# A change to a kernel

A Trainium2 kernel in raw Bass. Each change is traced through the code before it is run; then its result is given, and at the end why.

## The inputs

From the reference program:

~~~python
D_MODEL = 1024
BATCH = 1
SEQ = 128
DEPTH = 2
DEC_BATCH = 1
DEC_SEQ = 128
PAST_LEN = 128
GRID_W = 64
HEAD_DIM = 64
ROPE_THETA = 10000.0
ROPE_FREQS = HEAD_DIM // 4
Q_BLOCK = 128
RMS_EPS = 1e-6
N_EVEN = (DEPTH + 1) // 2
N_ODD = DEPTH // 2
A_Q_HEADS = 8
A_KV_HEADS = 2
A_GROUP = A_Q_HEADS // A_KV_HEADS
B_HEADS = 4
B_V_DIM = 2 * HEAD_DIM
A_Q_W = A_Q_HEADS * HEAD_DIM
A_KV_W = A_KV_HEADS * HEAD_DIM
B_QK_W = B_HEADS * 2 * HEAD_DIM
B_V_W = B_HEADS * B_V_DIM
AB_IN = A_Q_W + 2 * A_KV_W + 2 * B_QK_W + B_V_W
AB_OUT = A_Q_W + B_V_W
AB_SPLITS = (A_Q_W, A_Q_W + A_KV_W, A_Q_W + 2 * A_KV_W, A_Q_W + 2 * A_KV_W + B_QK_W,
             A_Q_W + 2 * A_KV_W + 2 * B_QK_W)
C_HEADS = 16
C_WIDTH = C_HEADS * HEAD_DIM
NA_ROWS = 8
NA_COLS = 16
N_EXPERTS = 16
N_GROUPS = 4
EXPERTS_PER_GROUP = N_EXPERTS // N_GROUPS
TOP_K = 2
D_EXPERT = 1024
kernel_name = 'hybrid_diffusion_prefix_step'
F32 = jnp.float32
~~~

The reference program's inputs, by name, type and shape:

~~~text
x_prompt: float32 [1, 128, 1024]
x_sample: float32 [1, 128, 1024]
cache_a_k: float32 [1, 1, 128, 2, 64]
cache_a_v: float32 [1, 1, 128, 2, 64]
cache_b_k: float32 [1, 1, 128, 4, 2, 64]
cache_b_v: float32 [1, 1, 128, 4, 128]
cache_c_k: float32 [1, 1, 128, 16, 64]
cache_c_v: float32 [1, 1, 128, 16, 64]
c: float32 [1, 1024]
c_ctx: float32 [1024]
w_mod: float32 [2, 1024, 6144]
b_mod: float32 [2, 6144]
norm_mix: float32 [2, 1024]
norm_ffn: float32 [2, 1024]
w_in_ab: float32 [1, 1024, 2304]
w_out_ab: float32 [1, 1024, 1024]
a_q_norm: float32 [1, 64]
a_k_norm: float32 [1, 64]
b_q_norm: float32 [1, 64]
b_k_norm: float32 [1, 64]
lam_q1: float32 [1, 64]
lam_k1: float32 [1, 64]
lam_q2: float32 [1, 64]
lam_k2: float32 [1, 64]
b_subln: float32 [1, 128]
w_in_c: float32 [1, 1024, 3072]
w_out_c: float32 [1, 1024, 1024]
c_q_norm: float32 [1, 64]
c_k_norm: float32 [1, 64]
c_rpb: float32 [1, 16, 15, 31]
w_router: float32 [1024, 16]
b_router: float32 [16]
w_gate: float32 [2, 16, 1024, 1024]
w_up: float32 [2, 16, 1024, 1024]
w_down: float32 [2, 16, 1024, 1024]
~~~

## The kernel

This version passes the check below. Parts that the changes do not touch are left out, as marked.

~~~python
import numpy as np
import concourse.bass as bass
from concourse import mybir
from contextlib import ExitStack
F32 = mybir.dt.float32
I32 = mybir.dt.int32
ALU = mybir.AluOpType
ACT = mybir.ActivationFunctionType
AX = mybir.AxisListType
D = 1024
P = 128
DC = D // P
TT = 2
LAYERS = 2
HD = 64
GRID_W = 64
# ... lines 17 to 21 left out
NE, NG, EG = 16, 4, 4
NA_COLS = 16
# ... lines 24 to 26 left out
SLOTS = 6
CAP = 64
ROUNDS_MAX = TT * P // CAP
PAIRS = NE // 2
# ... lines 31 to 33 left out
OUTSIDE = AHEAD + 2
# ... lines 35 to 38 left out
for _name, _n in (("ident", P), ("mhalf", HD),
                  ("upper", P), ("ones", P), ("iota", CAP), ("selg", 8),
                  ("neg", P), ("low4", 16), ("cos", HD), ("ssin", HD), ("thr", ROUNDS_MAX - 1),
                  ("before", ROUNDS_MAX * NE)):
# ... lines 43 to 46 left out
def constants():
# ... lines 48 to 61 left out
    first = np.clip(col - NA_COLS // 2, 0, GRID_W - NA_COLS)
    inside = (col[None, :] >= first[:, None]) & (col[None, :] < first[:, None] + NA_COLS)
# ... lines 64 to 72 left out
    block("before")[:] = -1.0 - CAP * np.repeat(np.arange(ROUNDS_MAX), NE)[None, :]
# ... lines 74 to 89 left out
FILL = {
    0: {"front": [("in", 0, 1), ("hT", 0, 0), ("in", 1, 1), ("in", 2, 1), ("in", 3, 1)],
        "head": [("mod", 0, 1, 0), ("in", 4, 1), ("mod", 0, 1, 1), ("in", 0, 0), ("mod", 0, 1, 2), ("in", 1, 0)],
        "keys": [("mod", 0, 1, 3), ("in", 2, 0)],
        "scores": [("in", 3, 0)],
        0: [("in", 4, 0), ("modT", 1), ("mod", 0, 2, 0)],
        1: [("T", 0), ("mod", 0, 2, 1), ("mod", 0, 2, 2), ("mod", 0, 2, 3)],
        2: [("modT", 2), ("mod", 1, 0, 0), ("mod", 1, 0, 1)],
        3: [("mod", 1, 0, 2), ("oT", 1), ("mod", 1, 0, 3)],
        4: [("wo", 0, 1), ("nextT", 0)],
        5: [("wo", 1, 1)],
# ... lines 101 to 107 stand in the diff
        "keys": [("in", 0, 0), ("in", 1, 0)],
        "scores": [("in", 2, 0), ("in", 3, 0)],
        0: [("in", 4, 0)],
        1: [("T", 0), ("mod", 1, 2, 0), ("in", 5, 0)],
        2: [("mod", 1, 2, 1)],
        3: [("mod", 1, 2, 2)],
        4: [("wo", 0, 1)],
# ... lines 115 to 121 stand in the diff
    if kind == "mod":
        return []
    if kind == "in":
        return [("qkv", l) + rest]
    if kind == "nextT":
        return [("modT", 1) + rest]
    if kind == "T":
        return [("T", l, rest[0], i) for i in range(2 + K_JOBS[l, rest[0]])]
    if kind == "hT":
        return [("hT", l) + rest + (h,) for h in range(2)]
    if kind == "xT":
        return [("xT", l, h) for h in range(2)]
# ... lines 134 to 140 stand in the diff
def dense_units(l):
    inputs, out = [("in", l, u) for u in range(IN_UNITS[l])], [("out", l, u) for u in range(2)]
    mods = lambda l, g: [("mod", l, g, k) for k in range(4)]
    if l == 0:
        return mods(0, 0) + inputs + mods(0, 1) + mods(0, 2) + mods(1, 0) + out + mods(1, 1)
    scales = mods(1, 2)
# ... lines 147 to 149 left out
def released(l):
    order = [("mod", 0, 0, k) for k in range(4)] if l == 0 else []
    for point in points(l):
        for item in FILL[l].get(point, []):
            if item[0] == "mod":
                order.append(item)
            elif item[0] in ("in", "wo") and item[2] == 0:
                order.append(("in" if item[0] == "in" else "out", l, item[1]))
    return order
EMPTIED_BY = {"vecT": "dve", "bT": "dve", "modT": "dve", "T": "act", "S": "act", "PT": "act",
              "O": "dve", "oT": "act", "wo": "dve", "hk": "act", "rc": "dve", "pos": "dve", "count": "dve"}
# ... lines 161 to 167 left out
def psum_jobs():
    names = [("vecT",), ("bT",)]
    for l in range(LAYERS):
        def add(*items):
            for item in items:
                names.extend(banks_of(l, item))
        add(("hT", 0, 1))
        if l == 0:
            add(("modT", 0))
# ... lines 177 to 192 left out
    def engine(name):
        kind = name[0]
        if kind == "hT":
            return "act" if name[2:4] == (1, 0) else ("act", "dve")[name[4]]
        if kind == "xT":
            return ("act", "dve")[name[2]]
        if kind == "rt":
# ... lines 200 to 205 left out
def build(nc, a):
    ctx = ExitStack()
    with ctx:
        def sb(name, shape, dt=F32):
            return ctx.enter_context(nc.sbuf_tensor(name, shape, dt))
        def sem(name):
            return ctx.enter_context(nc.semaphore(name))
        ring = [sb(f"ring{i}", [P, DC, UC]) for i in range(SLOTS)]
# ... lines 214 to 217 left out
        hT = sb("hT", [P, DC, TT * P])
# ... lines 219 to 227 left out
        cond = sb("cond", [P, DC, 32])
        modc = sb("modc", [P, LAYERS, 4, TT, DC])
# ... lines 230 to 233 left out
        wr = sb("wr", [P, DC, NE])
        br = sb("br", [P, NE])
        rc = sb("rc", [P, NE])
        lg = sb("lg", [P, NE])
# ... lines 238 to 242 left out
        sco = sb("sco", [P, TT, NE])
        sel = sb("sel", [P, TT, NE])
        cmp = sb("cmp", [P, 128])
        cmq = sb("cmq", [P, 128])
        top = sb("top", [P, TT, NE])
        gsum = sb("gsum", [P, TT * NG])
        chosen = sb("chosen", [P, TT, NE])
        gate = sb("gate", [P, TT, NE])
# ... lines 251 to 253 left out
        wr0 = cmq[:, :].rearrange("p (c e) -> p c e", c=DC)
        rounds = sb("rounds", [P, 1], I32)
        slot_of = sb("slot_of", [P, TT, NE])
        SLOT_COLS = ROUNDS_MAX * NE + 2
        slot_t = sb("slot_t", [P, TT, SLOT_COLS])
        gate_t = sb("gate_t", [P, TT, SLOT_COLS])
        bank = [ctx.enter_context(nc.psum_tensor(f"bank{i}", [P, 512], F32)) for i in range(8)]
        sums_bank = bank[0]
# ... lines 262 to 274 left out
        in_gbuf = gbuf[:, :, :].rearrange("p c n -> p (c n)").rearrange("p (c n) -> p c n", c=DC)
# ... lines 276 to 291 left out
        hT_flat = hT[:, :, :].rearrange("p c n -> p (c n)")
# ... lines 293 to 303 left out
        filled = sem("bank_filled")
        emptied = {"act": sem("bank_emptied_act"), "dve": sem("bank_emptied_dve")}
        last_mod = [sem(f"last_first_mod_loaded{r}") for r in range(2)]
        dense_ld = [sem(f"dense_loaded{i}") for i in range(SLOTS)]
        moe_used = [sem(f"moe_used{l}") for l in range(LAYERS)]
        moe_ld = [[sem(f"moe_loaded{l}_{i}") for i in range(SLOTS)] for l in range(LAYERS)]
        last_ld = [[sem(f"last_loaded{l}_{i}") for i in range(len(LAST_PIECES))] for l in range(LAYERS)]
        ahead_ld = [[sem(f"ahead_loaded{l}_{e}") for e in range(2)] for l in range(LAYERS)]
        ld_first, ld_const, ld_vec, ld_gb, ld_small, ld_router = (
            sem(n) for n in ("ld_first_const", "ld_const", "ld_vec", "ld_gate_bias", "ld_small", "ld_router"))
        ld_x = [sem(f"ld_x{t}") for t in range(TT)]
        ld_cache = [sem(f"ld_cache{l}") for l in range(LAYERS)]
        ld_bias = sem("ld_bias")
        turns = sem("turns")
        gbuf_unit_loaded = sem("gbuf_unit_loaded")
        out_kv = [sem(f"out_kv{l}") for l in range(LAYERS)]
        out_y = sem("out_y")
        cleared = sem("cleared")
        sig_ready, cond_ready, lam_dot, lam_exp, lam_ready = (
            sem(n) for n in ("sig_ready", "cond_ready", "lam_dot", "lam_exp", "lam_ready"))
        gate_spread = [sem(f"gate_spread{t}") for t in range(TT)]
        gates_out = sem("gates_out")
        gate_rows = nc.dram_tensor("gate_rows", (LAYERS, TT, D), F32, kind="Internal").ap()
        copies, bias_copied = nc.dram_tensor("bias_copies", (16, 3, 64, 32), F32, kind="Internal").ap(), sem("bias_copied")
# ... lines 328 to 333 stand in the diff
        max_ready, shared, o_ready = (sem(n) for n in ("max_ready", "probs_shared", "o_ready"))
        prompt_scored = sem("prompt_scored")
        router_scaled = sem("router_scaled")
        logit_max, mask_ready, rounds_ready = (sem(n) for n in ("logit_max", "mask_ready", "rounds_ready"))
        dve_step = sem("dve_step")
        M = [{n: sem(f"{n}{l}") for n in (
# ... lines 340 to 351 left out
            powers["norm", l, 1, 1], powers["norm", l, 1, 0] = ss[:, 1:2], ss[:, 0:1]
        jobs = [j for j in psum_jobs() if j]
        number = {name: k for k, (name, _) in enumerate(jobs)}
        engine_of = dict(jobs)
        done_at, seen = {}, {"act": 0, "dve": 0}
        for name, eng in jobs:
# ... lines 358 to 363 stand in the diff
            if j is None:
                after_loop.update(range(k, k + 7))
            else:
                k += 1
        units = ring_units(0) + ring_units(1)
        N0 = len(ring_units(0))
        mods_used = {u: i + 1 for i, u in enumerate(u for l in range(LAYERS) for u in released(l) if u[0] == "mod")}
# ... lines 371 to 373 left out
        for l in range(LAYERS):
            first = list(range(SLOTS)) if l == 0 else [MOE_RING[0][(i - OUTSIDE) % SLOTS] for i in range(SLOTS)]
            mine = ring_units(l)
            assert sorted(mine) == sorted(free_order[l])
            for i, u in enumerate(mine):
                place[u] = first[i] if i < SLOTS else place[free_order[l][i - SLOTS]]
# ... lines 380 to 394 left out
        def fill(name):
            return number[name] + 1
# ... lines 397 to 400 left out
        def read_at(unit):
            if unit[0] == "mod":
                l, group, k = unit[1:]
                return mod_used, mods_used[unit]
            kind, l, u = unit
            return filled, fill({"in": ("qkv", l, u, 0), "out": ("wo", l, u, 0)}[kind])
        def emptied_by(name):
            return emptied[engine_of[name]], done_at[name]
        def last_bank(t, u):
            return bank[2 + 2 * t + u]
        def bank_of(name):
            return bank[1 + (number[name] + SHIFT) % 7]
# ... lines 413 to 428 left out
        def _(sp):
            def load(g):
                u, slot = units[g], dense_slot(g)
                if u[0] == "mod":
                    l, group, k = u[1:]
                    src = a["w_mod"][l].rearrange("(p r) n -> p r n", r=8)[:, 2 * k:2 * k + 2, GC * group:GC * (group + 1)]
# ... lines 435 to 437 left out
            def experts(l):
# ... lines 439 to 486 left out
                sp.wait_ge(filled, fill(("S", l) + turn(l, TURNS - 1) + (1,)))
                load_ahead(0)
                load_kept(0, 3)
                sp.wait_ge(filled, fill(("wo", l, 1, 1)))
                load_ahead(1)
                sp.wait_ge(*emptied_by(("wo", l, 1, 1)))
                load_kept(1, 0)
                if l == 0:
                    sp.wait_ge(filled, fill(("oT", 0, 0)))
                load_kept(1, 3, 0)
                sp.wait_ge(filled, fill(last_value))
# ... lines 498 to 500 left out
                for k in range(free, SLOTS):
                    load_first(k)
                    if k == free + 1:
                        sp.wait_ge(filled, fill(("wo", l, 1, 0)))
                        load_kept(0, 1)
                        sp.wait_ge(*emptied_by(("wo", l, 1, 0)))
                        load_kept(1, 1)
                sp.wait_ge(filled, fill(("hT", l, 1, 0, 1)))
                load_kept(1, 2)
                sp.wait_ge(gates_taken, 3 + l)
                sp.wait_ge(filled, fill(("modT", 1, 1 + l)))
# ... lines 512 to 565 left out
        def _(pool):
# ... lines 567 to 576 left out
            pool.wait_ge(filled, fill(("qkv", 0, 1, 1)))
# ... lines 578 to 600 left out
            def spread_gates(l):
# ... lines 602 to 604 left out
                if l == 1:
                    pool.wait_ge(x_ready, 8)
                    pool.wait_ge(filled, fill(("S", 1) + turn(1, BATCHES - 1) + (1,)))
# ... lines 608 to 611 left out
            for l in range(LAYERS):
                if l == 1:
                    power("norm", 1, 0, 1)
                    power("norm", 1, 0, 0)
                    pool.wait_ge(filled, fill(("qkv", 1, 1, 1)))
# ... lines 617 to 626 left out
                pool.wait_ge(*emptied_by(("qkv", l, IN_UNITS[l] - 1, 0)))
# ... lines 628 to 643 left out
        def _(pe):
            order = iter(range(len(jobs)))
            def bank_free(name):
                k = number[name]
                assert k == next(order), name
                if k >= 7 and k not in after_loop:
                    pe.wait_ge(*emptied_by(jobs[k - 7][0]))
                return bank_of(name)
# ... lines 652 to 656 left out
            def transposes(name, parts):
                b = bank_free(name)
                for i, src in enumerate(parts):
                    ins = pe.transpose(b[:, i * P:(i + 1) * P], src, K("ident"))
                ins.then_inc(filled, 1)
            def mod(l, group, k):
                halves = (l, group, k) == (0, 0, 3)
# ... lines 664 to 669 stand in the diff
                            norm(0, 0, 1)
                            keep_busy(3, bank[5])
                        pe.wait_ge(last_mod[r], 16)
                    for j in range(4):
                        rows, cols = slice(32 * j, 32 * j + 32), w[:, r, :]
                        if 2 * group + j // 2 in (2, 5):
                            out, cols = sums_bank[rows, :], cols[:, UC * j:UC * (j + 1)]
                        else:
                            out = sums_bank[rows, :].rearrange("m (p c) -> m p c", c=4)
# ... lines 679 to 682 left out
            def mod_transposed(l, group):
                pe.wait_ge(mod_emptied, 3 * l + group + 1)
                if (l, group) == (0, 0):
                    keep_busy(1)
                b = bank_free(("modT", l, group))
# ... lines 688 to 690 left out
            def norm(l, kind, t):
                pe.wait_ge(xn_ready, 4 * l + 2 * kind + 2 - t)
                for h in range(2):
                    transposes(("hT", l, kind, t, h), [channels(xn(kind, t), 4 * h + i) for i in range(4)])
                if (l, kind, t) == (1, 1, 0):
                    keep_busy(5)
            def keep_busy(times, where=sums_bank):
                for _ in range(times):
                    pe.matmul(where[:, 0:P], K("ident"), K("ident"), start=True, stop=True)
            def project(l, u, t):
                if ("in", l, u) == APART:
                    pe.wait_ge(gbuf_unit_loaded, 16)
                    w = in_gbuf
                else:
# ... lines 705 to 714 stand in the diff
                b = bank_free(("wo", l, u, t))
                pe.wait_ge(*emptied_by(("O", l, t, ORDER[l][-1])))
                if l == 0:
                    pe.wait_ge(*emptied_by(("oT", 0, t)))
                for c in range(DC):
                    ins = pe.matmul(b[:, :], oT(l, t, c), w[:, c, :], start=c == 0, stop=c == DC - 1)
# ... lines 721 to 741 left out
            def scores(l, j):
                t, b = turn(l, j)
                if j % BATCHES == 0:
                    for i in range(2 + K_JOBS[l, t]):
                        pe.wait_ge(*emptied_by(("T", l, t, i)))
                nk = P * (1 + t)
                banks = [bank_free(("S", l, t, b, e)) for e in range(2)]
# ... lines 749 to 765 left out
            def values(l, j):
                t, b = turn(l, j)
                X, pt = qkv[t], PTs[:, j % 2]
                ob = bank_free(("O", l, t, b))
                for k in range(pt_jobs(l, t, b)):
                    pe.wait_ge(*emptied_by(("PT", l, t, b, k)))
                if j % BATCHES == 0:
                    pe.wait_ge(*emptied_by(("qkv", l, IN_UNITS[l] - 1, t)))
# ... lines 774 to 781 left out
                elif l == 0:
# ... lines 783 to 796 left out
            def logits(l, t):
                if t == 0:
                    pe.wait_ge(router_scaled, l + 1)
                pe.wait_ge(ld_router, 32)
                b = bank_free(("rt", l, t))
                for c in range(DC):
                    if c % 4 == 0:
# ... lines 804 to 822 stand in the diff
                    transposes(("xT", l, h), [channels(x[:, 0, :], 4 * h + i) for i in range(4)])
                if l == 1:
                    pe.wait_ge(mod_emptied, 6)
                    keep_busy(2)
            def positions(l):
                pe.wait_ge(ld_const, 16)
                if l == 1:
                    keep_busy(2)
                pe.wait_ge(mask_ready, l + 1)
                b = bank_free(("pos", l))
# ... lines 833 to 835 left out
                b = bank_free(("count", l))
                pe.matmul(b[:, 0:16], K("ones"), chosen[:, 0, :], start=True, stop=False)
                pe.matmul(b[:, 0:16], K("ones"), chosen[:, 1, :], start=False, stop=True).then_inc(filled, 1)
            def meanwhile(l, point):
                job = {"in": project, "modT": mod_transposed, "wo": out_project, "rt": logits, "hk": token_rows,
                       "oT": outputs_transposed, "hT": norm, "T": heads_transposed, "pos": positions}
                for item in FILL[l].get(point, []):
                    if item[0] == "mod":
                        mod(*item[1:])
                    elif item[0] == "nextT":
                        mod_transposed(1, item[1])
                    elif item[0] in ("rc", "xT"):
                        {"rc": shift_logits, "xT": rows_transposed}[item[0]](l)
# ... lines 849 to 864 left out
            def experts(l):
                m = M[l]
                def gather(n, halves=(0, 1)):
                    first = isinstance(n, int) and n == 0
                    pe.wait_ge(m["picked"], n + 1)
                    for h in halves:
                        if not first:
                            pe.wait_ge(m["gate_taken"], 2 * n + h - 1)
                        for c in range(4):
                            for t in range(TT):
                                at = (4 * h + c) * P
                                ins = pe.matmul(bank[2 if first and h else h][:, c * P:(c + 1) * P], htok(t)[:, at:at + P], pick[:, t, :],
# ... lines 877 to 884 left out
                def product(n, k, banks, lhs, ready, half_done=None):
# ... lines 886 to 891 left out
                    for e in range(2):
                        if apart:
                            pe.wait_ge(m[f"kept_loaded{e}"], 128)
                        elif kept:
# ... lines 896 to 938 left out
                        pe.matmul(bank[4 + 2 * t + u][:, :], K("selg")[:, i:i + 1].to_broadcast([P, P]), gates[:, l, :],
                                  start=True, stop=True).then_inc(m["gates_spread"], 1)
                def last_scatter():
                    for t in (1, 0):
                        for h in range(2):
                            pe.wait_ge(m["yd_gated"], 3 - 2 * t + h)
# ... lines 945 to 951 stand in the diff
                        ins = pe.transpose(bank[4 + h][:, c * P:(c + 1) * P], quarter(hid, h, c), K("ident"))
                    ins.then_inc(m["ht_done"], 1)
                last = number["modT", 1, 1] if l == 0 else number["count", 1]
                before, behind = ([jobs[k][0] for k in range(last - 6, last + 1) if (bank_of(jobs[k][0]) is bank[1]) == first] for first in (True, False))
                pe.wait_ge(*emptied_by(before[0]))
                for t in range(TT):
                    for h in range(2):
                        pe.wait_ge(*emptied_by(("hk", l, t, h)))
                pe.sem_inc(moe_used[l], SLOTS + OUTSIDE)
                def pair(n, final=False):
                    product(n, 0, (0, 1), hgT, m["hg_ready"])
                    if isinstance(n, int) and n == 0:
                        for name in behind:
                            pe.wait_ge(*emptied_by(name))
# ... lines 966 to 999 left out
                keep_busy(3 if l else 2)
# ... lines 1001 to 1011 left out
            for name, rows in ((("vecT",), vecs), (("bT",), bvec)):
                n, b = rows.shape[0], bank_free(name)
                for c in range(DC):
                    ins = pe.transpose(b[:, c * n:(c + 1) * n], channels(rows, c), K("ident")[0:n, 0:n])
                ins.then_inc(filled, 1)
            pe.wait_ge(cond_ready, 1)
            for k in range(4):
                mod(0, 0, k)
# ... lines 1020 to 1026 stand in the diff
                attention(l)
                experts(l)
        @block.scalar
        def _(act):
            for row, src in ((0, a["c_ctx"]), (1, a["c"]), (2, a["norm_mix"]), (4, a["norm_ffn"])):
                n = 2 if row >= 2 else 1
# ... lines 1033 to 1036 left out
            def mod(l, group):
                g = 3 * l + group
                act.wait_ge(mod_used, 4 * g + 4)
                if g:
                    act.wait_ge(filled, fill(("modT",) + divmod(g - 1, 3)))
                    act.wait_ge(gates_taken, 2 * l + max(group - 1, 0))
                act.activation(m4[:, :], sums_bank[:, :], ACT.Copy).then_inc(mod_emptied, 1)
# ... lines 1044 to 1050 left out
                                       accum_out=ss[:, at:at + 1]).then_inc(half_squares if u == 0 else ssq_ready, 1)
                    return
                act.wait_ge(*((ld_x[t], 16) if done == 0 else (x_ready, done - 2 * t)))
                act.activation(xn(kind, t), x[:, t, :], ACT.Square, accum_out=ss[:, t:t + 1]).then_inc(ssq_ready, 1)
            def modulate(l, kind, t):
                act.wait_ge(mod_ready, 2 * l + kind + 1)
# ... lines 1057 to 1062 stand in the diff
                        act.wait_ge(filled, fill(name))
                    ins = act.activation(hT[:, c, t * P:(t + 1) * P], bank_of(name)[:, c % 4 * P:(c % 4 + 1) * P], ACT.Identity,
                                         bias=modc[:, l, 2 * kind, t, c:c + 1], scale=modc[:, l, 2 * kind + 1, t, c:c + 1])
                ins.then_inc(emptied["act"], 1)
            def rows_transposed(l):
                name = ("xT", l, 0)
                act.wait_ge(filled, fill(name))
                act.activation(hT[:, 0:4, 0:P], bank_of(name)[:, :].rearrange("p (c q) -> p c q", c=4), ACT.Copy).then_inc(emptied["act"], 1)
            def router(l, t):
                act.wait_ge(logit_max, TT * l + 2 - t)
                ins = act.activation(sco[:, t, :], bank_of(("rt", l, 1))[:, 0:NE] if t else lg[:, :], ACT.Exp, bias=st2[:, t:t + 1],
                                     accum_out=st2[:, 2 + t:3 + t])
                ins.then_inc(emptied["act"] if t else prompt_scored, 1)
            def token_rows(l, t):
                act.wait_ge(out_kv[l], 64 if l == 0 else 32)
                for h in range(2):
                    name = ("hk", l, t, h)
                    act.wait_ge(filled, fill(name))
                    act.activation(htok(t)[:, h * UC:(h + 1) * UC], bank_of(name)[:, :], ACT.Copy).then_inc(emptied["act"], 1)
            def project(l, u, t):
                name, n, m = ("qkv", l, u, t), unit_cols(("in", l, u)), squared_cols(l, u)
                b = bank_of(name)
                act.wait_ge(filled, fill(name))
# ... lines 1086 to 1090 left out
                else:
                    ins.then_inc(emptied["act"], 1)
            def heads_transposed(l, t):
                own = P * t
                for i in range(2 + K_JOBS[l, t]):
                    name = ("T", l, t, i)
                    act.wait_ge(filled, fill(name))
                    src = bank_of(name)[:, :].rearrange("p (c q) -> p c q", c=4)
                    if i < 2:
                        dst = QT[:, 4 * i:4 * i + 4, :]
                    elif l == 1:
                        at = 0 if i >= 4 else own
                        dst = KT[:, 4 * (i % 2):4 * (i % 2) + 4, at:at + P]
                    elif i == 2:
                        for kv in range(2):
                            for half in range(2):
                                ins = act.activation(KT[64 * half:64 * half + 64, kv, 0:own + P],
                                                     bank_of(name)[64 * kv:64 * kv + 64, 0:own + P], ACT.Copy)
                        ins.then_inc(emptied["act"], 1)
# ... lines 1110 to 1113 left out
                    act.activation(dst, src, ACT.Copy).then_inc(emptied["act"], 1)
            def exps(l, j):
# ... lines 1116 to 1118 left out
                if j >= 2:
                    pt, pb = turn(l, j - 2)
                    act.wait_ge(filled, fill(("PT", l, pt, pb, pt_jobs(l, pt, pb) - 1)))
                for e in range(2):
                    for i in range(2):
                        h = 2 * e + i
                        ins = act.activation(PR[:, j % 2, h, 0:nk], bank_of(("S", l, t, b, e))[:, i * nk:(i + 1) * nk], ACT.Exp,
                                             bias=nm[:, j % 2, h:h + 1], scale=SCALE, accum_out=rs[:, j % 2, h:h + 1])
                    ins.then_inc(emptied["act"], 1)
            def probs_transposed(l, j):
# ... lines 1129 to 1131 left out
                for k in range(pt_jobs(l, t, b)):
                    name = ("PT", l, t, b, k)
                    act.wait_ge(filled, fill(name))
                    act.activation(PTs[:, j % 2, k * per:(k + 1) * per, :],
                                   bank_of(name)[:, 0:per * P].rearrange("p (c q) -> p c q", c=per),
                                   ACT.Copy).then_inc(emptied["act"], 1)
            def outputs_transposed(l, t):
                act.wait_ge(filled, fill(("oT", 0, t)))
                act.activation(oT(0, t, 4, 4), bank_of(("oT", 0, t))[:, :], ACT.Copy).then_inc(emptied["act"], 1)
            def meanwhile(l, point):
                for item in FILL[l].get(point, []):
                    if item[0] == "in" and engine_of[("qkv", l) + item[1:]] == "act" or item[0] == "in" and squared_cols(l, item[1]):
                        project(l, *item[1:])
                    elif item[0] == "mod" and item[3] == 3:
                        mod(*item[1:3])
                    elif item[0] in ("oT", "hT", "T"):
                        {"oT": outputs_transposed, "hT": modulate, "T": heads_transposed}[item[0]](l, *item[1:])
# ... lines 1149 to 1164 left out
            def experts(l):
                m = M[l]
                def gathered(n):
                    for h in range(2):
                        act.wait_ge(m["gathered"], 2 * n + h + 1)
                        first = isinstance(n, int) and n == 0
                        act.activation(hgT[:, 4 * h:4 * h + 4, :], bank[2 if first and h else h][:, :].rearrange("p (c s) -> p c s", c=4),
# ... lines 1172 to 1207 left out
            act.wait_ge(*emptied_by(("vecT",)))
            act.activation(sig[:, :], vT[:, 0:16], ACT.Sigmoid).then_inc(sig_ready, 1)
            for l in range(LAYERS):
                norm(l, 0, 1)
                if l == 0:
                    mod(0, 0)
                modulate(l, 0, 1)
                norm(l, 0, 0)
                meanwhile(l, "front")
                if l == 0:
                    act.wait_ge(lam_dot, 1)
# ... lines 1219 to 1228 stand in the diff
                    mod(1, 1)
                token_rows(l, 0)
                experts(l)
        @block.vector
        def _(dve):
            steps = [0]
# ... lines 1235 to 1243 left out
            def mod(l, group):
                name = ("modT", l, group)
                dve.wait_ge(filled, fill(name))
                columns = bank_of(name)[:, :].rearrange("p (c j s) -> p s j c", c=4, j=4)[:, 0:TT, :, :]
                shaped = [v for v in (2 * group, 2 * group + 1) if v not in (2, 5)]
# ... lines 1249 to 1253 left out
                ins.then_inc(emptied["dve"], 1)
                for v in (2, 5):
                    if v // 2 == group:
# ... lines 1257 to 1265 left out
                if group != 1:
                    dve.wait_ge(*emptied_by(name))
                    dst, g0 = modc[:, l, 1 if group == 0 else 3, :, :], 16 + 8 * group + 8 * l
                    dve.scalar_tensor_tensor(out=dst, in0=dst, scalar=1.0, in1=vT[:, g0:g0 + 8].unsqueeze(1).to_broadcast([P, TT, DC]),
                                             op0=ALU.add, op1=ALU.mult).then_inc(mod_ready, 1)
                if group == 2:
                    dve.wait_ge(mod_ready, 2 * l + 2)
                    dve.wait_ge(ld_router, 32)
                    dve.tensor_tensor(wr0, wr[:, :, :], modc[:, l, 3, 0, :].unsqueeze(2).to_broadcast([P, DC, NE]), ALU.mult).then_inc(router_scaled, 1)
# ... lines 1275 to 1283 left out
                ask(("norm", l, kind, t), D)
            def normed_rows(l, kind, t):
                taken(("norm", l, kind, t))
                dve.tensor_scalar(xn(kind, t), x[:, t, :], ss[:, t:t + 1], None, ALU.mult).then_inc(xn_ready, 1)
            def modulate(l, kind, t):
                dve.wait_ge(mod_ready, 2 * l + kind + 1)
# ... lines 1290 to 1303 stand in the diff
            def largest_logit(l, t):
# ... lines 1305 to 1311 stand in the diff
                then(dve.tensor_reduce(st2[:, t:t + 1], bank_of(name)[:, 0:NE] if t else lg[:, :], AX.X, ALU.max))
                dve.tensor_scalar(st2[:, t:t + 1], st2[:, t:t + 1], -1.0, None, ALU.mult).then_inc(logit_max, 1)
            def project(l, u, t):
                name, n, m = ("qkv", l, u, t), unit_cols(("in", l, u)), squared_cols(l, u)
                if m:
                    dve.wait_ge(squares, squares_of(name))
                    at = 32 * t + u * (UC // HD)
                    dve.tensor_reduce(hss[:, at:at + m // HD], bank_of(name)[:, 0:m].rearrange("p (h d) -> p h d", d=HD),
                                      AX.X, ALU.add).then_inc(emptied["dve"], 1)
                elif t == 1:
                    dve.wait_ge(filled, fill(name))
                    dve.tensor_copy(qkv[1][:, u * UC:u * UC + n], bank_of(name)[:, 0:n]).then_inc(emptied["dve"], 1)
            def heads_of(t, lo, n):
                return qkv[t][:, lo:lo + n * HD].rearrange("p (h d) -> p h d", d=HD)
            def qk_asked(l, t):
                dve.wait_ge(*emptied_by(("qkv", l, 3, t)))
# ... lines 1328 to 1364 left out
            def maxima(l, j):
                t, b = turn(l, j)
                nk = P * (1 + t)
                if j >= 2:
                    dve.wait_ge(*emptied_by(("S", l) + turn(l, j - 2) + (1,)))
                if (l, t) == (1, 1):
                    if j == 0:
                        dve.wait_ge(bias_masked, 1)
                    for e in range(2):
                        name = ("S", l, t, b, e)
                        dve.wait_ge(filled, fill(name))
                        s = bank_of(name)[:, 0:2 * nk].rearrange("p (h k) -> p h k", h=2)[:, :, P:2 * P]
                        ins = dve.tensor_tensor(s, s, bias[:, 4 * b + e:4 * b + e + 3:2, :], ALU.add)
                    then(ins)
                for e in range(2):
                    name = ("S", l, t, b, e)
                    dve.wait_ge(filled, fill(name))
                    s = bank_of(name)[:, 0:2 * nk].rearrange("p (h k) -> p h k", h=2)
# ... lines 1383 to 1385 left out
            def shares(l, j):
                t, b = turn(l, j)
                nk, s, r = P * (1 + t), j % 2, rinv[:, j % 2, :]
                dve.wait_ge(*emptied_by(("S", l, t, b, 1)))
# ... lines 1390 to 1402 left out
            def outputs(l, j):
                t, b = turn(l, j)
                name = ("O", l, t, b)
                dve.wait_ge(filled, fill(name))
                at = 768 + 256 * (b - 2)
                dst = qkv[t][:, at:at + 256] if l == 0 and b >= 2 else oT(l, t, 2 * b, 2)
                dve.tensor_copy(dst, bank_of(name)[:, 0:256]).then_inc(emptied["dve"], 1)
            def sub_asked(t):
                v = qkv[t][:, 768:1280].rearrange("p (h d) -> p h d", h=4)
                w = qkv[t][:, 0:512].rearrange("p (h d) -> p h d", h=4)
                dve.wait_ge(*emptied_by(("O", 0, t, 3)))
# ... lines 1414 to 1421 left out
            def out_project(l, u, t):
                name, k, cols = ("wo", l, u, t), 2 * t + u, slice(u * UC, (u + 1) * UC)
                dve.wait_ge(gate_spread[t], 16 * (l + 1))
                dve.wait_ge(filled, fill(name))
                dve.tensor_tensor(tmp[:, k % 2, :], bank_of(name)[:, :], gbuf[:, k, :], ALU.mult).then_inc(emptied["dve"], 1)
                dve.wait_ge(*emptied_by(name))
                dve.tensor_tensor(x[:, t, cols], x[:, t, cols], tmp[:, k % 2, :], ALU.add).then_inc(x_ready, 1)
            def meanwhile(l, point):
                for item in FILL[l].get(point, []):
                    if item[0] in ("in", "modT", "wo", "hT"):
                        {"in": project, "modT": mod, "wo": out_project, "hT": modulate}[item[0]](l, *item[1:])
                    elif item[0] == "nextT":
                        mod(1, item[1])
# ... lines 1435 to 1475 left out
            def router(l):
                flat = lambda v: v[:, :, :].rearrange("p t e -> p (t e)")
                per_token = lambda v: v.unsqueeze(2).to_broadcast([P, TT, NE])
                dve.wait_ge(*emptied_by(("rt", l, 1)))
                dve.wait_ge(prompt_scored, l + 1)
                then(dve.reciprocal(st2[:, 2:4], st2[:, 2:4]))
                then(dve.tensor_tensor(sco[:, :, :], sco[:, :, :], per_token(st2[:, 2:4]), ALU.mult))
                then(dve.tensor_tensor(sel[:, :, :], sco[:, :, :], br[:, :].unsqueeze(1).to_broadcast([P, TT, NE]), ALU.add))
                dve.wait_ge(ld_const, 16)
                beaten(flat(top), flat(sel), TT * NG, EG)
                then(dve.scalar_tensor_tensor(out=flat(chosen), in0=flat(top), scalar=float(EG - 2), in1=flat(sel), op0=ALU.is_lt, op1=ALU.mult))
                dve.tensor_scalar(flat(top), flat(top), float(EG - 2), None, ALU.is_lt)
                then(dve.tensor_reduce(gsum[:, :], flat(chosen).rearrange("p (g i) -> p g i", i=EG), AX.X, ALU.add))
                beaten(cnt8[:, :], gsum[:, :], TT, NG)
                by_group = lambda v: flat(v).rearrange("p (g i) -> p g i", i=EG)
                dve.scalar_tensor_tensor(out=by_group(chosen), in0=cnt8[:, :].unsqueeze(2).to_broadcast([P, TT * NG, EG]), scalar=0.0,
                                         in1=by_group(top), op0=ALU.is_equal, op1=ALU.mult).then_inc(mask_ready, 1)
                dve.wait_ge(mask_ready, l + 1)
                then(dve.tensor_tensor(gate[:, :, :], sco[:, :, :], chosen[:, :, :], ALU.mult))
                then(dve.tensor_reduce(st2[:, 2:4], gate[:, :, :], AX.X, ALU.add))
                then(dve.reciprocal(st2[:, 2:4], st2[:, 2:4]))
                then(dve.tensor_tensor(gate[:, :, :], gate[:, :, :], per_token(st2[:, 2:4]), ALU.mult))
                by_rounds = lambda v: v.unsqueeze(1).to_broadcast([P, ROUNDS_MAX, NE])
                table = lambda v, t: v[:, t, 0:ROUNDS_MAX * NE].rearrange("p (r e) -> p r e", e=NE)
                dve.memset(slot_t[:, :, ROUNDS_MAX * NE:], -1.0)
                dve.memset(gate_t[:, :, ROUNDS_MAX * NE:], 0.0)
                for t in range(TT):
                    dve.tensor_copy(table(gate_t, t), by_rounds(gate[:, t, :]))
                name = ("pos", l)
                dve.wait_ge(filled, fill(name))
                b = bank_of(name)
                dve.scalar_tensor_tensor(out=slot_of[:, :, :], in0=b[:, 0:32].rearrange("p (t e) -> p t e", t=TT), scalar=1.0,
                                         in1=chosen[:, :, :], op0=ALU.add, op1=ALU.mult).then_inc(emptied["dve"], 1)
                dve.wait_ge(*emptied_by(name))
            def slots(l):
                name = ("count", l)
                by_rounds = lambda v: v.unsqueeze(1).to_broadcast([P, ROUNDS_MAX, NE])
                table = lambda v, t: v[:, t, 0:ROUNDS_MAX * NE].rearrange("p (r e) -> p r e", e=NE)
                dve.wait_ge(filled, fill(name))
                dve.tensor_reduce(cnt[:, 0:1], bank_of(name)[:, 0:16], AX.X, ALU.max).then_inc(emptied["dve"], 1)
                dve.wait_ge(*emptied_by(name))
                for t in range(TT):
                    ins = dve.tensor_tensor(table(slot_t, t), by_rounds(slot_of[:, t, :]), K("before").rearrange("p (r e) -> p r e", e=NE), ALU.add)
# ... lines 1519 to 1524 left out
            def experts(l):
# ... lines 1526 to 1548 left out
                def hidden(n, h):
# ... lines 1550 to 1553 left out
                    elif isinstance(n, int) and n == 0:
# ... lines 1555 to 1605 left out
                if l == 0:
                    mod(1, 1)
# ... lines 1608 to 1614 left out
                if l == 0:
                    add_last(end, 1, 0)
                    add_last(end, 1, 1)
                    gate_down(0, 0)
                    norm_asked(1, 0, 1)
                    gate_down(0, 1)
                    normed_rows(1, 0, 1)
# ... lines 1622 to 1627 stand in the diff
                    gate_down(0, 0)
                    gate_down(0, 1)
                    for t in (1, 0):
                        for u in range(2):
                            add_last(end, t, u)
            for name, dst in ((("vecT",), vT), (("bT",), bT)):
                dve.wait_ge(filled, fill(name))
                dve.tensor_copy(dst[:, :].rearrange("p (r c) -> p c r", c=DC),
                                bank_of(name)[:, 0:dst.shape[1]].rearrange("p (c r) -> p c r", c=DC)).then_inc(emptied["dve"], 1)
# ... lines 1637 to 1640 left out
            for l in range(LAYERS):
                if l == 0:
                    norm_asked(0, 0, 1)
                    normed_rows(0, 0, 1)
                    mod(0, 0)
# ... lines 1646 to 1655 left out
                qk_norm(l, 1)
                if l == 0:
                    rotate()
                    dve.wait_ge(lam_exp, 1)
                    then(dve.tensor_tensor(lam[:, 0:1], lam[:, 3:4], lam[:, 2:3], ALU.subtract))
                    then(dve.tensor_scalar(lam[:, 0:1], lam[:, 0:1], -LAM_INIT, None, ALU.add))
# ... lines 1662 to 1670 stand in the diff
                router(l)
                experts(l)
_INS = ["x_prompt", "x_sample", "cache_a_k", "cache_a_v", "cache_b_k", "cache_b_v", "cache_c_k", "cache_c_v",
        "c", "c_ctx", "w_mod", "b_mod", "norm_mix", "norm_ffn", "w_in_ab", "w_out_ab", "a_q_norm", "a_k_norm",
        "b_q_norm", "b_k_norm", "lam_q1", "lam_k1", "lam_q2", "lam_k2", "b_subln", "w_in_c", "w_out_c",
        "c_q_norm", "c_k_norm", "c_rpb", "w_router", "b_router", "w_gate", "w_up", "w_down"]
# ... lines 1677 to 1697 left out
~~~

## The check

Each version is built for the chip and then run in the instruction-level simulator with its race detector on. The run must end, and the outputs must be finite and agree with the reference within bounds. A version can fail by a data race, a semaphore race, a deadlock, NaN or inf, wrong values, a read of memory that it has not written, or a refusal by the build. The simulator fills memory that was never written with NaN and refuses most reads of bytes that still belong to an earlier tile. The race detector takes semaphore waits and drains, with what follows from them, as order. Queue order serves between TensorE's matmuls and transposes, except in the row-tile case below; on another engine it does not order a compute instruction's write after an earlier compute instruction's read, whatever the distance. It also counts as data races, when nothing orders them, two engines on one PSUM bank and 32-partition quadrant, reads included; two matmuls from different row tiles of one tiling mode into one bank and quadrant; and two Pool instructions in which different Q7 cores both read or both write the same 16 partitions, the cores being counted from each operand's start partition. A wait on an engine's compute instruction covers its earlier compute instructions. Most reads of SBUF or PSUM bytes last written under another tensor's name are refused, padding included.

## Change 1, to the kernel above

~~~diff
--- before.py
+++ after.py
@@ -101,7 +101,7 @@
         (6,): [("mod", 1, 1, 0)],
         6: [("oT", 0)],
         (7,): [("mod", 1, 1, 1)],
-        7: [("hT", 1, 1), ("wo", 0, 0), ("rt", 1), ("wo", 1, 0), ("rc",), ("xT",), ("mod", 1, 1, 2),
+        7: [("hT", 1, 1), ("wo", 0, 0), ("rt", 1), ("hk", 1), ("wo", 1, 0), ("rc",), ("xT",), ("mod", 1, 1, 2),
             ("rt", 0), ("hT", 1, 0), ("mod", 1, 1, 3), ("hk", 0), ("pos",), ("nextT", 1)]},
     1: {"front": [("in", 0, 1), ("hT", 0, 0), ("in", 1, 1), ("in", 2, 1), ("in", 3, 1)],
         "head": [("in", 4, 1), ("in", 5, 1)],
@@ -115,7 +115,7 @@
         5: [("wo", 1, 1)],
         (6,): [("mod", 1, 2, 3)],
         (7,): [("modT", 2)],
-        7: [("hT", 1, 1), ("wo", 0, 0), ("rt", 1), ("wo", 1, 0), ("rc",), ("xT",),
+        7: [("hT", 1, 1), ("wo", 0, 0), ("hk", 1), ("wo", 1, 0), ("rt", 1), ("xT",),
             ("rt", 0), ("hT", 1, 0), ("hk", 0), ("pos",)]}}
 def banks_of(l, item):
     kind, rest = item[0], item[1:]
@@ -134,7 +134,7 @@
     if kind == "hk":
         return [("hk", l, rest[0], h) for h in range(2)]
     if kind == "rt":
-        return [("rt", l, rest[0])] + (banks_of(l, ("hk", 1)) if rest[0] else [])
+        return [("rt", l, rest[0])]
     if kind == "pos":
         return [("pos", l), ("count", l)]
     return [(kind, l) + rest]
@@ -328,6 +328,8 @@
         mod_used, mod_emptied, mod_ready, gates_taken = (
             sem(n) for n in ("mod_used", "mod_emptied", "mod_ready", "gates_taken"))
         half_squares = sem("half_squares")
+        shift_ready, shift_taken = sem("shift_logits_ready"), sem("shift_logits_taken")
+        chunk_ready = {"act": sem("chunk_modulated_act"), "dve": sem("chunk_modulated_dve")}
         power_asked, power_taken = sem("power_asked"), sem("power_taken")
         ssq_ready, xn_ready, x_ready = sem("ssq_ready"), sem("xn_ready"), sem("x_ready")
         copied, squares, normed, bias_masked = sem("qkv_copied"), sem("squares"), sem("qk_normed"), sem("bias_masked")
@@ -358,6 +360,8 @@
             seen[eng] += 1
             done_at[name] = seen[eng]
         one, other = ("modT", 0, 0), ("hT", 0, 0, 1, 1)
+        done_at[one], done_at[other] = done_at[other], done_at[one]
+        one, other = ("rt", 1, 1), ("xT", 1, 0)
         done_at[one], done_at[other] = done_at[other], done_at[one]
         after_loop, k = set(), 0
         for j in psum_jobs():
@@ -664,6 +668,8 @@
                 w = rows2[3 if halves else arrived(("mod", l, group, k))]
                 if k == 0 and 3 * l + group:
                     pe.wait_ge(mod_emptied, 3 * l + group)
+                if (l, group, k) == (1, 2, 0):
+                    pe.wait_ge(shift_taken, 1)
                 for r in range(2):
                     if halves:
                         if r == 1:
@@ -705,10 +711,17 @@
                     w = ring[arrived(("in", l, u))]
                 n = unit_cols(("in", l, u))
                 b = bank_free(("qkv", l, u, t))
+                first = (u, t) == (0, 1)
                 for h in range(2):
-                    pe.wait_ge(*emptied_by(("hT", l, 0, t, h)))
-                for c in range(DC):
-                    ins = pe.matmul(b[:, 0:n], hT[:, c, t * P:(t + 1) * P], w[:, c, 0:n], start=c == 0, stop=c == DC - 1)
+                    if not first:
+                        pe.wait_ge(*emptied_by(("hT", l, 0, t, h)))
+                for i in range(DC):
+                    c = 4 * (i % 2) + i // 2
+                    if first and i < 6:
+                        pe.wait_ge(chunk_ready[("act", "dve")[i % 2]], 3 * l + i // 2 + 1)
+                    elif first:
+                        pe.wait_ge(*emptied_by(("hT", l, 0, t, i % 2)))
+                    ins = pe.matmul(b[:, 0:n], hT[:, c, t * P:(t + 1) * P], w[:, c, 0:n], start=i == 0, stop=i == DC - 1)
                 ins.then_inc(filled, 1)
             def out_project(l, u, t):
                 w = ring[arrived(("out", l, u))]
@@ -804,19 +817,17 @@
                         pe.wait_ge(*emptied_by(("hT", l, 1, 1, c // 4) if t else ("xT", l, c // 4)))
                     ins = pe.matmul(b[:, 0:NE], hT[:, c, t * P:(t + 1) * P], (wr if t else wr0)[:, c, :], start=c == 0, stop=c == DC - 1)
                 ins.then_inc(filled, 1)
-                if t == 1:
-                    token_rows(l, 1)
             def token_rows(l, t):
                 for h in range(2):
                     pe.wait_ge(*emptied_by(("hT", l, 1, t, h)))
                     transposes(("hk", l, t, h), [hT[:, 4 * h + i, t * P:(t + 1) * P] for i in range(4)])
             def shift_logits(l):
-                pe.wait_ge(mod_ready, 2 * l + 2)
+                pe.wait_ge(*emptied_by(("modT", l, 1)))
                 pe.wait_ge(ld_router, 32)
-                b = bank_free(("rc", l))
+                b = bank_free(("rc", 0)) if l == 0 else sums_bank
                 for c in range(DC):
                     ins = pe.matmul(b[:, 0:NE], modc[:, l, 2, 0, c:c + 1].to_broadcast([P, P]), wr[:, c, :], start=c == 0, stop=c == DC - 1)
-                ins.then_inc(filled, 1)
+                ins.then_inc(filled if l == 0 else shift_ready, 1)
             def rows_transposed(l):
                 pe.wait_ge(x_ready, 8 * l + 4)
                 for h in range(2):
@@ -945,7 +956,7 @@
                             pe.matmul(last_bank(t, h)[:, :], GT[:, t, :], ydg[t][:, h * UC:(h + 1) * UC],
                                       start=True, stop=True).then_inc(m["scattered"], 1)
                         if (l, t) == (0, 1):
-                            keep_busy(8)
+                            shift_logits(1)
                 def hidden_transposed(n, h):
                     pe.wait_ge(m["hid_done"], 2 * n + h + 1)
                     for c in range(4):
@@ -1020,7 +1031,6 @@
             for l in range(LAYERS):
                 if l == 1:
                     norm(1, 0, 1)
-                    keep_busy(7)
                 else:
                     mod_transposed(0, 0)
                 meanwhile(l, "front")
@@ -1057,6 +1067,8 @@
                 name = ("hT", l, kind, t, 0)
                 act.wait_ge(filled, fill(name))
                 for c in range(8 if (kind, t) == (1, 0) else 4):
+                    if (kind, t) == (0, 1) and c:
+                        ins.then_inc(chunk_ready["act"], 1)
                     if c == 4:
                         ins.then_inc(emptied["act"], 1)
                         name = ("hT", l, 1, 0, 1)
@@ -1219,10 +1231,13 @@
                     act.activation(lam[:, 2:4], lam[:, 0:2], ACT.Exp).then_inc(lam_exp, 1)
                 attention(l)
                 modulate(l, 1, 1)
-                router(l, 1)
+                if l == 0:
+                    router(l, 1)
                 token_rows(l, 1)
                 norm(l, 1, 0)
                 rows_transposed(l)
+                if l == 1:
+                    router(l, 1)
                 router(l, 0)
                 modulate(l, 1, 0)
                 if l == 0:
@@ -1290,14 +1305,17 @@
                 name = ("hT", l, kind, t, 1)
                 dve.wait_ge(filled, fill(name))
                 for c in range(4):
+                    if (kind, t) == (0, 1) and c:
+                        ins.then_inc(chunk_ready["dve"], 1)
                     ins = dve.tensor_scalar(hT[:, 4 + c, t * P:(t + 1) * P], bank_of(name)[:, c * P:(c + 1) * P],
                                             modc[:, l, 2 * kind + 1, t, 4 + c:5 + c], modc[:, l, 2 * kind, t, 4 + c:5 + c],
                                             ALU.mult, ALU.add)
                 ins.then_inc(emptied["dve"], 1)
             def prompt_rows(l):
-                name = ("rc", l)
-                dve.wait_ge(filled, fill(name))
-                dve.tensor_copy(rc[:, :], bank_of(name)[:, 0:NE]).then_inc(emptied["dve"], 1)
+                if l == 0:
+                    name = ("rc", 0)
+                    dve.wait_ge(filled, fill(name))
+                    dve.tensor_copy(rc[:, :], bank_of(name)[:, 0:NE]).then_inc(emptied["dve"], 1)
                 name = ("xT", l, 1)
                 dve.wait_ge(filled, fill(name))
                 dve.tensor_copy(hT[:, 4:8, 0:P], bank_of(name)[:, :].rearrange("p (c q) -> p c q", c=4)).then_inc(emptied["dve"], 1)
@@ -1305,7 +1323,7 @@
                 name = ("rt", l, t)
                 dve.wait_ge(filled, fill(name))
                 if t == 0:
-                    dve.wait_ge(*emptied_by(("rc", l)))
+                    dve.wait_ge(*(emptied_by(("rc", 0)) if l == 0 else (shift_taken, 1)))
                     dve.scalar_tensor_tensor(out=lg[:, :], in0=bank_of(name)[:, 0:NE], scalar=ss[:, 0:1], in1=rc[:, :],
                                              op0=ALU.mult, op1=ALU.add).then_inc(emptied["dve"], 1)
                     dve.wait_ge(*emptied_by(name))
@@ -1622,6 +1640,8 @@
                     add_last(end, 0, 0)
                     modulate(1, 0, 1)
                     add_last(end, 0, 1)
+                    dve.wait_ge(shift_ready, 1)
+                    dve.tensor_copy(rc[:, :], sums_bank[:, 0:NE]).then_inc(shift_taken, 1)
                     norm_asked(1, 0, 0)
                     normed_rows(1, 0, 0)
                 else:
@@ -1662,9 +1682,12 @@
                 attention(l)
                 modulate(l, 1, 1)
                 out_project(l, 0, 0)
-                largest_logit(l, 1)
+                if l == 0:
+                    largest_logit(l, 1)
                 out_project(l, 1, 0)
                 prompt_rows(l)
+                if l == 1:
+                    largest_logit(l, 1)
                 norm_asked(l, 1, 0)
                 normed_rows(l, 1, 0)
                 largest_logit(l, 0)
~~~

### Trace

1. Hunks in diff order.
- FILL layer 0 point 7 gains `("hk", 1)` after `("rt", 1)`.
- FILL layer 1 point 7 loses `("rc",)`, puts `("hk", 1)` before `wo(1,0)` and `rt 1` after it.
- `banks_of` for "rt" no longer adds the hk names.
- New semaphores: `shift_ready`, `shift_taken`, `chunk_ready` (act and dve).
- `done_at` of `("rt",1,1)` and `("xT",1,0)` are swapped.
- PE `mod(1,2,0)` waits `shift_taken`.
- PE `project` interleaves chunks and waits per chunk when `(u,t)==(0,1)`.
- PE `logits` no longer calls `token_rows`.
- `shift_logits` waits for the emptied modT; layer 1 writes `sums_bank` (bank 0).
- `last_scatter` runs `shift_logits(1)` where `keep_busy(8)` stood; `keep_busy(7)` goes.
- ScalarE `modulate` increments `chunk_ready`; layer 1 `router(1,1)` moves behind `rows_transposed`.
- VectorE `modulate` increments likewise; `prompt_rows` and `largest_logit` branch on layer; the end of `experts(0)` copies `rc`; layer 1 `largest_logit(1,1)` moves behind `prompt_rows`.

2. Job order in layer 0. Previously `rt 1` expanded to rt, hk h0, hk h1, and `logits` called `token_rows(l,1)`. Now FILL lists hk directly after rt and `meanwhile` maps "hk" to `token_rows`. The order is rt(0,1), hk(0,1,0), hk(0,1,1), wo(0,1,0), rc as before. `assert k == next(order)` holds, and ScalarE still runs `router(0,1)` then `token_rows(0,1)`.

3. Job order in layer 1. Jobs are hT(1,1) h0/h1, wo(0,0), hk(1) h0/h1, wo(1,0), rt(1), xT h0/h1, rt(0), hT(1,0) h0/h1, hk(0) h0/h1, pos, count. PE walks the same list. Does ScalarE empty in the counted order? It runs `modulate(1,1,1)`, `token_rows(1,1)`, norm, `rows_transposed`, `router(1,1)`: hT h0, hk, hk, xT h0, rt 1. In the list rt 1 precedes xT h0. Between them no job belongs to ScalarE, so with a, a+1 as counts the swap gives xT h0 = a and rt 1 = a+1. That matches. VectorE empties hT h1, wo(0,0), wo(1,0), xT h1, rt 0: list order, and rc takes no number.

4. Can the new order stall? With rt 1 as job k, hk(0) h1 is job k+7 and waits for its release. ScalarE releases it after xT h0 and after `logit_max` ≥ 3, which VectorE raises in `largest_logit(1,1)` after `prompt_rows`. `prompt_rows` needs xT h1 (job k+2), filled after PE waits `x_ready` 8·1+4 = 12, fed by `out_project(1,1,0)` earlier on VectorE. No cycle. `logits(1,0)` waits for `("xT",1,c//4)` with the swapped smaller value, which is the right one; VectorE's `router` waits `emptied_by(("rt",1,1))` with a+1, after `sco[:,1,:]` is written.

5. Does losing one job disturb the bank hand-over to `experts(1)`? Numbers from xT h0 on are one lower, so banks rotate. `before` and `behind` are computed from `bank_of`, so they follow. The first gather writes banks 0 and 2. The seven tail jobs are rt 0, hT h0/h1, hk h0/h1, pos, count. ScalarE's readers there come no later than hk, and `pe.wait_ge(*emptied_by(("hk", l, t, h)))` covers them; the VectorE readers are covered by PE's waits on `before[0]` and on the names in `behind`. The lines raising `picked` are left out, as is `SHIFT`; nothing printed leaves a reader unordered.

6. Chunk handshake. For (kind,t) = (0,1) ScalarE loops c = 0..3; at c = 1, 2, 3 it attaches an increment to the previous instruction, and the fourth carries `emptied`. That is 3 per layer; VectorE does the same on chunks 4..7. PE takes i = 0: c 0, act ≥ 3l+1; i = 1: c 4, dve ≥ 3l+1; i = 4: c 2, act ≥ 3l+3; i = 5: c 6, dve ≥ 3l+3; i = 6: c 3, emptied h0; i = 7: c 7, emptied h1. All eight chunks appear once; start is at i = 0, stop at i = 7. In layer 1 the base of 3 is exactly layer 0's total. Each instruction has only one increment from this path, as `emptied` goes to the last. Later units still wait for both halves.

7. Is anything in hT rewritten under the early reads? Writers start after `fill(("hT",...))`, a PE transpose after all earlier PE reads, and every chunk is written once in this phase. This closes.

8. `shift_logits(1)`: the operand `modc[:, 1, 2, 0, c]` is v = 3, group 1. VectorE `mod` writes the shaped vectors, then `ins.then_inc(emptied["dve"], 1)`; the wait on `emptied_by(("modT", 1, 1))` covers it. The old `mod_ready` wait concerned the group 2 scale, which this product does not read. `wr` is covered by `ld_router` 32. In layer 0 the same holds with modT(0,1). VectorE runs `mod(1,1)` in `experts(0)` before the final adds, so PE does not wait in a circle.

9. Bank 0. Earlier readers: the deleted `keep_busy(8)` wrote the same bank at the same point, after the `yd_gated` waits for t = 1, so does the new write need anything more? It touches the same bank and all quadrants, so the same order covers it. Its first matmul has `start=True`; the Trainium skill's PSUM page says this clears the bits of the bank over the written quadrants, so eight matmuls sum correctly. Next, who writes bank 0 before VectorE copies it? `keep_busy(7)` is gone; layer 1's front and head use bank jobs in banks 1 to 7; the first mod is `mod(1,2,0)` at point 1, which waits `shift_taken` 1. The printed keep_busy calls of layer 1 come after it. `bank[4+h]` and `last_bank` (2 to 5) do not touch bank 0.

10. `rc`: VectorE's new write follows its read in `largest_logit(0,0)`. Queue order alone would not serve there, but that instruction increments emptied and `dve.wait_ge(*emptied_by(name))` follows it. The later read waits `(shift_taken, 1)`, so the write is visible; the Trainium skill's VectorE page warns that DRAIN alone would not suffice. Both sides go by the same tensor name, from PSUM fp32, legal for VectorE.

11. VectorE's wait on `shift_ready`: it sits after `add_last(end,0,1)`. PE issues the shift between the t = 1 and t = 0 scatters, needing only waits already met, so it comes first.

12. `st2`, `sco`, `lg`: moving `largest_logit(1,1)` leaves logit_max order t = 1 (3), then t = 0 (4); `router(1,1)` and `router(1,0)` wait 3 and 4. `norm(1,1,0)` writes `ss`, which neither moved step uses for t = 1.

13. Weighing: the riskiest new access is the layer 1 shift sum lying in bank 0 across the layer boundary; `pe.wait_ge(shift_taken, 1)` in `mod(1,2,0)` closes it. The swapped counts match ScalarE's real order. Residual doubt lies in left-out lines on banks. The forecast is a pass.

Verdict before the run: it passes the check (chance of passing: 83 in 100).

### Result

The version failed with a data race.

~~~text
PsumBankConflict: PSUM bank conflict (core 0): PE WRITE(bank2) and the earlier DVE READ(bank2) both use PSUM bank 2, partitions 0-31, and nothing orders them: the earlier instruction is DVE instruction #360 and engine PE is only synchronized with DVE instructions through #359.
Prior Instruction I-5140 : DVE TensorTensor wait:S[scattered0]>=R[DVE_tmp_5137] out=[dt.float32@x_set:[[2048, 128], [1, 512]]] in=[dt.float32@x_set:[[2048, 128], [1, 512]], dt.float32@bank2_set:[[512, 128], [1, 512]]] op=AluOpType.add  update:S[x_ready]++1
Current Instruction I-2547 :  PE Matmult wait:S[chunk_modulated_act]>=4 out=[dt.float32@bank2_set:[[512, 128], [1, 512]]] in=[dt.float32@ring0_set:[[4096, 128], [1, 512]], dt.float32@hT_set+128:[[2048, 128], [1, 128]]] start_tensor_calc=True stop_tensor_calc=False tile_size=(128, 128) tile_position=(0, 0) 
~~~

## Trying a fix

PE's I-2547 writes bank 2 after `chunk_modulated_act` >= 4: the first matmul of `project(1, 0, 1)`, at i = 0. VectorE's I-5140, its #360, adds bank 2 to `x`: `add_last(end, 0, 0)`, as `last_bank(0, 0)` is `bank[2]`. PE knows VectorE only through #359. VectorE runs that add after `normed_rows(1, 0, 1)` and before `modulate(1, 0, 1)`, so `xn_ready` does not cover it. The old waits for both hT halves did, through VectorE's half; the change's `if not first:` drops them and asks VectorE only at i = 1. Step 6 orders the chunks, not the bank. PE needs a VectorE event behind #360 before i = 0. VectorE's first chunk increment is one and keeps the interleaving. Layer 0 shares the line; no earlier VectorE reader of its bank is printed.

~~~diff
--- before.py
+++ after.py
@@ -713,4 +713,6 @@
                 b = bank_free(("qkv", l, u, t))
                 first = (u, t) == (0, 1)
+                if first:
+                    pe.wait_ge(chunk_ready["dve"], 3 * l + 1)
                 for h in range(2):
                     if not first:
~~~

In layer 1 `chunk_modulated_dve` reaches 4 only with VectorE's first chunk, which follows #360, so the wait covers the bank 2 read. The i = 1 wait asks the same count again, harmlessly. No cycle arises: both hT halves are filled and both t = 0 scatters issued before `project`. Bank 3 is safe, since its next writer waits for `normed_rows(1, 0, 0)`. The risk left is a hidden fault in layer 1's rotated banks or around `sums_bank`, partly in left-out lines. Chance of passing: 77 in 100.

The patched version passed the check.

The run confirms that the wait before i = 0 ends the race and that no second fault shows; the patched version was not run on a chip. It cures the fault, because VectorE's first chunk follows the add. It gives up starting the first matmul on ScalarE's chunk alone, in layer 0 too, where no printed line needs the extra wait. The chunk interleaving stays.

## Why change 1 failed

The deciding rule is in the Trainium skill's PSUM page: TensorE writing a bank and quadrant while VectorE reads it raises an error and corrupts the read.

Before the change, the h = 1 wait of `project` ordered this pair, although it was written for `hT`. `bank_free` evidently gives no wait here, as it skips jobs in `after_loop`. Its wait would not have covered the add either: it asks only for the release of the job seven earlier, and the final sums in `last_bank` are not jobs. The same overlap could occur on the chip, where this was not run.

The trace in hindsight. Step 6 went wrong. It recounted `pe.wait_ge(chunk_ready[("act", "dve")[i % 2]], 3 * l + i // 2 + 1)` correctly, but tested it only as a guard on `hT`. Step 7 then asked only about rewrites of `hT`. No step asked what the pair of waits, now put off to i = 6 and 7, had also ordered before the first matmul, namely the output bank `b`.

The printed code showed the danger. `if k >= 7 and k not in after_loop` can leave the first jobs after the expert loop without a wait, and `last_bank` puts the final sums in banks 2 to 5. Which bank the projection receives depends on unprinted values, but the lost tie to VectorE was visible.

Step 9 named `last_bank` (2 to 5) only to clear bank 0, and step 13 ranked bank 0 as the riskiest access. The bank 0 and count-swap reasoning otherwise agrees with the printed lines, and the patched version passed with those parts unchanged.

To carry over. When a wait before a matmul group is removed, put off or split, check what the waits left before the first matmul prove about other engines' last accesses to its output PSUM bank and quadrants, above all where the bank allocator's own waits do not count those accesses.
